# A change to a kernel

A Trainium2 kernel in raw Bass. Each change is traced through the code before it is run; then its result is given, and at the end why.

## The inputs

From the reference program:

~~~python
D_MODEL = 1024
BATCH = 1
SEQ = 512
DEPTH = 1
D_MIX = D_MODEL
ATT_HEADS = 8
ATT_HEAD_DIM = 64
ATT_WIDTH = ATT_HEADS * ATT_HEAD_DIM
DILATED_PATTERNS = ((128, 1), (512, 4), (2048, 16))
Q_BLOCK = 128
ROPE_THETA = 10000.0
GLA_HEADS = 4
GLA_KEY_DIM = 64
GLA_VAL_DIM = 128
GLA_KEY_WIDTH = GLA_HEADS * GLA_KEY_DIM
GLA_VAL_WIDTH = GLA_HEADS * GLA_VAL_DIM
GLA_GATE_RANK = 16
GLA_GATE_NORMALIZER = 16.0
GLA_CHUNK = 64
IN_SPLITS = (ATT_WIDTH, ATT_WIDTH, ATT_WIDTH, GLA_KEY_WIDTH, GLA_KEY_WIDTH,
             GLA_VAL_WIDTH, GLA_VAL_WIDTH, GLA_GATE_RANK)
D_IN = sum(IN_SPLITS)
N_EXPERTS = 32
TOP_K = 4
D_FF = D_MODEL
SWIGLU_LIMIT = 7.0
SWIGLU_ALPHA = 1.702
MOE_BLOCK = 128
NORM_EPS = 1e-6
N_MOD = 6
CHUNK = 64
D_MIX_2 = D_MODEL
D_POOL = D_MIX_2 // 2
POOL_WINDOWS = (2, 4, 8, 16)
N_POOL_GROUPS = len(POOL_WINDOWS)
POOL_GROUP = D_POOL // N_POOL_GROUPS
D_RWKV = D_MIX_2 - D_POOL
RWKV_HEAD = 64
N_RWKV_HEADS = D_RWKV // RWKV_HEAD
DECAY_LORA = 64
def setup_inputs(seed=0):
    out = dict(first_inputs(seed))
    for name, value in second_inputs(seed + 1).items():
        if name != "x":
            out[name + "_2"] = value
    return out
def setup_inputs(seed=0):
    import zlib
    import numpy as np
    out = dict(_drawn_inputs(seed))
    spreads = {}
    factors = {'b_gate_up': 6.79,
     'b_down': 8.0,
     'g_post_ffn': 3.218,
     'pool_scale_2': 3.828,
     'a0_2': 3.377,
     'k_k_2': 7.205,
     'k_a_2': 2.739,
     'gn_gain_2': 3.206,
     'gn_bias_2': 7.855}
    for name, (base, spread) in spreads.items():
        noise = np.random.default_rng([zlib.crc32(name.encode()), seed]).standard_normal(out[name].shape)
        drawn = base * np.exp(spread * noise) if base else spread * noise
        out[name] = __import__('jax').numpy.asarray(drawn.astype(out[name].dtype))
    for name, factor in factors.items():
        out[name] = (out[name] * factor).astype(out[name].dtype)
    return out
~~~

## The kernel

This version passes the check below. Parts that the changes do not touch are left out, as marked.

~~~python
from contextlib import ExitStack
import numpy as np
import concourse.bass as bass
from concourse import mybir
F32 = mybir.dt.float32
F32R = mybir.dt.float32r
I16 = mybir.dt.int16
I32 = mybir.dt.int32
U32 = mybir.dt.uint32
ALU = mybir.AluOpType
ACT = mybir.ActivationFunctionType
AX = mybir.AxisListType
P = 128
S = 512
NT = S // P
D = 1024
KT = D // P
HA, DA = 8, 64
HG, DK, DV = 4, 64, 128
RANK = 16
D_IN = 3 * HA * DA + 2 * HG * DK + 2 * HG * DV + RANK
QA, KA, VA = 0, 512, 1024
QG, KG, VG, RG, LR = 1536, 1792, 2048, 2560, 3072
NE, TOPK = 32, 4
SLOTS = 32
QUARTERS = 4
EXTRA = (S * TOPK) // (SLOTS + 1)
NO_ROW = QUARTERS * S * TOPK
TOKENS, PAIRS = 0, 1
TOKEN_ROW = NO_ROW | QUARTERS * S - 1
NBLK = NE + EXTRA
PLACES = -(-S // SLOTS)
CODES = NE * PLACES
LINE = 32
ENDS = 2 * P
TABLE = ENDS + NE + LINE
MEMORY = 229344 // 4
WARM = 40
PLACE_START = 512
CHUNK = 2048
CHUNKS = 12
EARLY = 10
UNDER_PROJ = 6
STAGED = 23
RING = 3
AHEAD_FILLED = RING - 1
AHEAD = 4
PART = CHUNK // QUARTERS
WHOLE_NUMBERS = float(2 ** 23)
GLU = PART // 2
GN_EPS = 64e-5
EPS = 1e-6
LIMIT, ALPHA = 7.0, 1.702
GLU_MAX = float(ALPHA * LIMIT / (1.0 + np.exp(-ALPHA * LIMIT)))
CH = 64
D_IN2 = 3200
NF2 = D_IN2 // P
LOG_DECAY = float(np.exp(-0.5))
WINDOWS = (2, 4, 8, 16)
MU0, W00, A00, KK0, KA0, RK0, GG0, GB0, PS0 = 0, 13, 17, 21, 25, 29, 33, 37, 41
NCOL = 45
NCOL1 = 4 * KT
BLOCK, ONES, CUM, SUF, BEFORE, CAUSAL = range(6)
IDENT = 6
NSQ = 7
KEPT = 1
LEVEL0, PAIR_GT, SAME, LT, LE = 0, 5, 6, 7, 8
NTRI = 2 * (NSQ - 1 - KEPT)
def square_constants():
    i = np.arange(P)[:, None]
    j = np.arange(P)[None, :]
    same = i // CH == j // CH
    m = np.zeros((NSQ, P, P), np.float32)
    m[IDENT] = i == j
    m[ONES] = 1.0
    m[BLOCK] = same
    m[CUM] = (same & (i <= j)) / 16.0
    m[SUF] = (same & (i > j)) / 16.0
    m[BEFORE] = i < j
    m[CAUSAL] = same & (i <= j)
    return np.ascontiguousarray(m.transpose(1, 0, 2))
def chunk_constants():
    i = np.arange(P)[:, None] % CH
    j = np.arange(CH)[None, :]
    m = np.zeros((NTRI, P, CH), np.float32)
    for n in range(5):
        s = 2 << n
        m[LEVEL0 + n] = (i // (2 * s) == j // (2 * s)) & (i // s < j // s)
    m[PAIR_GT] = (i // 2 == j // 2) & (i > j)
    m[SAME] = i == j
    m[LT] = i < j
    m[LE] = i <= j
    return np.ascontiguousarray(m.transpose(1, 0, 2))
def attention_constant():
    t = np.arange(S)[:, None]
    j = np.arange(S)[None, :]
    d = t - j
    n = sum(((d >= 0) & (d % dil == 0) & (d <= window)).astype(np.float64)
            for window, dil in ((128, 1), (512, 4), (2048, 16)))
    m = np.where(n > 0, np.log(np.maximum(n, 1)), -1e30).astype(np.float32)
    return np.ascontiguousarray(m.reshape(NT, P, S).transpose(1, 0, 2))
def rope_constant():
    half = DA // 2
    freq = (10000.0 ** (-np.arange(half, dtype=np.float32) / half)).astype(np.float32)
    ang = np.arange(S, dtype=np.float32)[:, None] * freq[None, :]
    cs = np.stack([np.cos(ang), np.sin(ang)], 1).astype(np.float32)
    both = np.stack([cs * DA ** -0.5, cs], 1)
# ... lines 108 to 117 left out
def row_constant():
    return np.ascontiguousarray((np.arange(P) // SLOTS + NO_ROW)[:, None].astype(np.float32))
# ... lines 120 to 128 left out
        self.sem, self.n = sem, 0
# ... lines 130 to 140 left out
        self.sem = lambda n: ctx.enter_context(nc.semaphore(n))
# ... lines 142 to 150 left out
        def sem(name):
            own.append(self.nc.alloc_semaphore(name))
            return own[-1]
# ... lines 154 to 164 left out
def routing(k, scope):
# ... lines 166 to 170 left out
    k.table = k.sb("table", [1, TABLE], I32, at=scope)
# ... lines 172 to 178 left out
def gather_rows(k, pool, i, code, out, at, done):
# ... lines 180 to 182 left out
    pool.indirect_dma_start(
        out=out[:], out_offset=None, in_=k.d["h2"].rearrange("t (c n) -> (t c) n", c=QUARTERS),
        in_offset=bass.IndirectOffsetOnAxis(ap=k.slot[:, at:at + 1], axis=0),
        bounds_check=QUARTERS * S - 1, oob_is_err=False).then_inc(done, 16)
# ... lines 187 to 197 left out
def combine_memory(k):
# ... lines 199 to 202 left out
    free = place(18) + 10752
# ... lines 204 to 207 left out
    k.stage2 = fixed("stage2", [P, 3, KT, P], free)
    k.gate2_back = fixed("gate2_back", [P, D], free + 3 * 4 * D)
    k.pair = fixed("diff_pooled", [P, 2, S], free + 4 * 4 * D)
    k.low_at, k.mid_at, k.z2_end = place(0), place(12), free
    k.high_at = free + 5 * 4 * D
    k.fixed = fixed
    sem = k.sem
    k.b_in = sem("b_down_in")
    k.gate2_in = sem("gate2_in")
# ... lines 217 to 225 left out
def load_x(k, sp, t):
    sp.dma_start(k.x_back[:, t, :], k.d["x_mixed"][t * P:(t + 1) * P, :]).then_inc(k.x_in[t], 16)
# ... lines 228 to 230 left out
def stage_front(k, front):
# ... lines 232 to 234 left out
    k.gate2 = k.sb("gate2", [P, D], at=front)
# ... lines 236 to 245 left out
    WB = 512
# ... lines 247 to 258 left out
    with ExitStack() as ctx:
        sb = lambda n, s, dt=F32: k.sb(n, s, dt, at=ctx)
        sem = k.stage_semaphores(ctx)
# ... lines 262 to 265 left out
        acc = sb("mod_acc", [P, 2, WB])
        gain = sb("gain", [P, D])
        table = sb("rope_table", [P, NT, 2, 2, DA // 2])
# ... lines 269 to 377 left out
        with nc.Block() as block:
            @block.sync
            def _(sp):
                sp.dma_start(col[:], d["cols_1"]).then_inc(col_in, 16)
                sp.dma_start(k.x[:], d["x"].rearrange("(t p) n -> p t n", p=P)).then_inc(x_in, 16)
                for n, (kind, j, part) in enumerate(items):
                    if (kind, j) == ("in", 3):
                        sp.dma_start(table[:], d["rope"]).then_inc(rope_in, 16)
# ... lines 386 to 533 left out
            def _(pe):
# ... lines 535 to 549 left out
                def scale_sums(half):
                    pe.wait_ge(scale_ready, half + 1)
                    out = k.bank(scale_bank[half])
                    for c in range(4):
                        mm = pe.matmul(out[:, c:c + 1], acc[:, half, c * P:(c + 1) * P], ones[:, 0:1],
                                       start=True, stop=True)
                    mm.then_inc(scale_ps, 1)
                def mod_sum(b):
# ... lines 558 to 562 left out
                    pe.matmul(k.bank(0), ones, acc[:, b % 2, :], start=True, stop=True).then_inc(mod_ps, 1)
# ... lines 564 to 690 left out
            def _(dve):
# ... lines 692 to 711 left out
                def scale_products(half, part):
                    products(items.index(("scale", half, part)), acc[:, half, :], None)
                    if part:
                        dve.sem_inc(scale_ready, 1)
                def row_products(b):
# ... lines 717 to 720 left out
                    for part in range(2):
                        products(items.index(("row", b, part)), acc[:, b % 2, :],
# ... lines 723 to 761 left out
                def rotate(t):
                    dve.wait_ge(proj_done, NT + t + 1)
                    x = k.proj[:, t, 0:2 * S].rearrange("p (h two n) -> p h two n", two=2, n=DA // 2)
                    cs = [table[:, t, :, c, :].unsqueeze(2).broadcast_to([P, 2, HA, DA // 2]) for c in range(2)]
# ... lines 766 to 815 left out
                dve.tensor_tensor(k.gate2[:], k.mod[:, 3, :], gain[:], ALU.mult)
# ... lines 817 to 839 left out
        sem = k.stage_semaphores(ctx)
# ... lines 841 to 1095 left out
def stage_router(k, front):
    nc, d = k.nc, k.d
    with ExitStack() as ctx:
        sb = lambda n, s, dt=F32: k.sb(n, s, dt, at=ctx)
        sem = k.stage_semaphores(ctx)
# ... lines 1101 to 1156 left out
        with nc.Block() as block:
            @block.sync
            def _(sp):
# ... lines 1160 to 1165 left out
                sp.dma_start(d["gate2"], k.gate2[0:1, :]).then_inc(gate2_out, 16)
# ... lines 1167 to 1341 left out
            def _(dve):
# ... lines 1343 to 1433 left out
                dve.tensor_scalar(k.table[:, ENDS:ENDS + NE], cnt[0:1, 1, :], -1.0, None, ALU.add)
                dve.tensor_copy(k.table[:, TABLE - 1:TABLE], cnt[0:1, 1, NE - 1:NE])
                dve.tensor_scalar(k.table[:, TABLE - 2:TABLE - 1], cnt[0:1, 1, NE - 1:NE], -1.0, None, ALU.add)
# ... lines 1437 to 1444 left out
                dve.tensor_copy(k.table[:, 0:2 * P], k.bank(5)[0:1, 0:2 * P])
# ... lines 1446 to 1449 left out
def stage_experts(k, ctx):
# ... lines 1451 to 1453 left out
    sem = k.stage_semaphores(ctx)
# ... lines 1455 to 1490 left out
    lin_ready = sem("lin_ready")
    glu_ready = sem("glu_ready")
    hidden_ready = sem("hidden_ready")
    turned_ps = sem("hidden_turned_ps")
    hT_ready = sem("hiddenT_ready")
    y_read = sem("expert_y_read")
    y_due = sem("expert_y_due")
    y_free = sem("expert_y_free")
    y_seen = sem("expert_y_seen")
    scatter_ready = sem("scatter_ready")
    y_out = sem("expert_y_out")
    last_out = k.last_out
    gate_diff = sem("gate_diff")
    gate_exp = sem("gate_exp")
    def units_on(eng):
        return eng.value_load(k.table[0:1, TABLE - 1:TABLE], min_val=NE, max_val=NBLK)
    def expert_on(eng, i):
        return eng.value_load(k.table[0:1, bass.ds(i, 1)], min_val=0, max_val=NE - 1)
    def after(eng, sem, n):
        if not isinstance(n, int) or n > 0:
            eng.wait_ge(sem, n)
    def staged(i, e, c, first, size):
        at = (e * CHUNKS + c) % STAGED * CHUNK + first
        return staging[:, bass.ds(at, size)]
    def filled(eng, i, pos):
        eng.wait_ge(act_filled, i * CHUNKS + (pos + 1))
        eng.wait_ge(dve_filled, i * CHUNKS + (pos + 1))
    def sync(sp):
        up = lambda e, q: d["w_gate_up"][(e * KT + q) * P:(e * KT + q + 1) * P, :]
        down = lambda e, m: d["w_down"][(e * 4 + m) * P:(e * 4 + m + 1) * P, :]
        def free(c, last):
            if c < KT:
                sp.wait_ge(chunk_done, last * CHUNKS + (c + 1))
            else:
                sp.wait_ge(chunk_done, last * CHUNKS + (CHUNKS + c + 1))
        def arrived(m):
            sp.wait_ge(raw_in[m % STAGED], 16 * (m // STAGED + 1))
            sp.sem_inc(chunk_in, 1)
        for m in range(RING):
            arrived(m)
        for c in range(QUARTERS):
            sp.dma_start(raw_bias[c * NE:(c + 1) * NE, :], d["b_gate_up"][:, c * PART:(c + 1) * PART]
                         ).then_inc(bias_in, 16)
        sp.dma_start(quarter[:], d["quarters"]).then_inc(quarter_in, 16)
        for m in range(RING, EARLY - AHEAD):
            arrived(m)
        for m in range(EARLY, NE * CHUNKS):
            e, c = m // CHUNKS, m % CHUNKS
            old = m - STAGED
            if old >= 0:
                if old % CHUNKS == 0 or old == 0:
                    of = old // CHUNKS
                    last = sp.value_load(k.table[0:1, ENDS + of:ENDS + of + 1], min_val=0, max_val=NBLK - 1)
                free(old % CHUNKS, last)
            sp.dma_start(staging[:, m % STAGED * CHUNK:(m % STAGED + 1) * CHUNK],
                         up(e, c) if c < KT else down(e, c - KT)).then_inc(raw_in[m % STAGED], 16)
            arrived(m - AHEAD)
        free(KT - 1, last)
        rest = iter(range(NE * CHUNKS - AHEAD, NE * CHUNKS))
        arrived(next(rest))
        for m in range(3):
            sp.dma_start(b_down_rows(k)[m * NE:(m + 1) * NE, :], d["b_down"]).then_inc(k.b_in, 16)
        arrived(next(rest))
        load_slice(k, sp, 0)
        arrived(next(rest))
        sp.dma_start(k.gate2_back[:], row(d["gate2"])).then_inc(k.gate2_in, 16)
        arrived(next(rest))
        sp.dma_start(flat(k.pair[:]), row(d["norm_gain_2"][0:1, :])).then_inc(k.gain_in, 16)
        load_slice(k, sp, 1)
        last = sp.value_load(k.table[0:1, ENDS + NE - 1:ENDS + NE], min_val=0, max_val=NBLK - 1)
        free(KT - 1, last)
        for t in range(2):
            load_x(k, sp, t)
    def gpsimd(pool):
        units = units_on(pool)
        chain = k.pool_chain.on(pool)
        def slot_list(i):
            code = pool.value_load(k.table[0:1, bass.ds(i + P, 1)], min_val=0, max_val=CODES - 1)
            return bass.ds(code, 1)
        def gather(i, out, at, done):
            gather_rows(k, pool, i, slot_list(i), out, at, done)
        def find_rows(n, at):
            pool.tensor_copy(k.slot[:, at:at + 1], k.lists[:, PAIRS, slot_list(n)]).then_inc(scatter_ready, 1)
        def scatter_rows(src, at, done):
            pool.sem_inc(y_seen, 1)
            pool.indirect_dma_start(
                out=d["expert_rows"].rearrange("r (c n) -> (r c) n", c=QUARTERS),
                out_offset=bass.IndirectOffsetOnAxis(ap=k.slot[:, at:at + 1], axis=0), in_=src[:], in_offset=None,
                bounds_check=NO_ROW - 1, oob_is_err=False).then_inc(done, 16)
        def move_rows(i):
            pool.wait_ge(rows_in, 16 * i - 16)
            pool.wait_ge(rows_ps, i)
            pool.sem_inc(rows_free, 1)
            pool.tensor_copy(rows[:], landing[:]).then_inc(rows_here, 1)
            pool.wait_ge(rows_here, i - 1)
            pool.sem_inc(rows_moved, 1)
        def store_rows(n):
            after(pool, y_out, 16 * n)
            pool.sem_inc(y_due, 1)
            find_rows(n, 3)
            pool.wait_ge(y_read, n + 1)
            pool.sem_inc(y_due, 1)
            pool.tensor_copy(leaving[:], y[:]).then_inc(y_free, 1)
            pool.wait_ge(scatter_ready, n + 1)
            pool.wait_ge(y_free, n + 2)
            scatter_rows(leaving, 3, y_out)
        for tile in (rows, landing):
            chain(pool.memset(tile[:], 0.0))
        gather(1, rows, 2, second_in)
        gather(2, landing, 0, rows_in)
        move_rows(2)
        gather(3, landing, 0, rows_in)
        pool.sem_inc(y_free, 1)
        move_rows(3)
        gather(4, landing, 0, rows_in)
        store_rows(0)
        with pool.Fori(2, units) as i:
            move_rows(i + 2)
            gather(i + 3, landing, 0, rows_in)
            store_rows(i - 1)
        end = pool.value_load(k.table[0:1, TABLE - 2:TABLE - 1], min_val=NE - 1, max_val=NBLK - 1)
        find_rows(end, 4)
        pool.wait_ge(scatter_ready, end + 1)
        pool.wait_ge(y_read, end + 1)
        scatter_rows(y, 4, last_out)
        pool.wait_ge(rows_in, 16 * units + 16)
        pool.wait_ge(y_out, 16 * end)
        pool.sem_inc(k.over, 1)
    def tensor(pe):
        ident = k.ident[:]
        for _ in range(4):
            pe.matmul(k.bank(3)[:, 0:P], ident, ident, start=True, stop=True)
        units = units_on(pe)
        def turn_rows(i, src=rows):
            if isinstance(i, int) and i < 2:
                pe.wait_ge((k.first_in, second_in)[i], 16)
            else:
                pe.wait_ge(rows_here, i - 1)
            after(pe, rowsT_ready, i)
            for b in range(2):
                mm = pe.transpose(k.bank(6)[:, b * P:(b + 1) * P], src[:, b * P:(b + 1) * P], ident)
            mm.then_inc(rows_ps, 1)
        def add_bias(i):
            pe.wait_ge(pick_ready, i + 1)
            first = not (isinstance(i, int) and i == 0)
            if first:
                pe.wait_ge(lin_ready, i)
                pe.wait_ge(glu_ready, i)
            for part in range(2):
                mm = pe.matmul(k.bank(0), pick[:], bias[:, part, :], start=first and part == 0,
                               stop=not first and part == 1, skip_group_check=True)
            mm.then_inc(pick_used, 1)
        def up(i, e, qs=range(KT)):
            first = isinstance(i, int) and i == 0
            for q in qs:
                if q == 0:
                    pe.wait_ge(rowsT_ready, i + 1)
                filled(pe, i, q)
# ... lines 1649 to 1692 left out
        end = pe.value_load(k.table[0:1, TABLE - 2:TABLE - 1], min_val=NE - 1, max_val=NBLK - 1)
# ... lines 1694 to 1698 left out
    def scalar(act):
# ... lines 1700 to 1714 left out
        def rows_turned(i, done):
            act.wait_ge(rows_ps, i + 1)
            after(act, chunk_done, done)
            act.activation(rowsT[:].rearrange("p b n -> p (b n)"), k.bank(6)[:, 0:2 * P], ACT.Copy
                           ).then_inc(rowsT_ready, 1)
        def read_y(n, done):
            act.wait_ge(chunk_done, done)
# ... lines 1722 to 1760 left out
        end = act.value_load(k.table[0:1, TABLE - 2:TABLE - 1], min_val=NE - 1, max_val=NBLK - 1)
        read_y(end, units * CHUNKS + CHUNKS)
    def vector(dve):
        chain = k.dve_chain.on(dve)
# ... lines 1765 to 1828 left out
        choices = NT * TOPK
        spare = (NE - 1) * CHUNKS - 1
        scratch = staging[:, spare % STAGED * CHUNK:spare % STAGED * CHUNK + choices * NE]
# ... lines 1832 to 1862 left out
def stage_second(k, experts):
    nc, d = k.nc, k.d
    k.sq = k.fixed("sq_back", [P, NSQ - 1, P], k.mid_at)
    k.x, k.gate2, mixer = k.x_back, k.gate2_back, k.mixer
    k.silu_b, k.beta, k.rho, k.bonus, k.v_tok = (
        mixer[:, n].rearrange("p (a s) -> p a s", a=4) for n in (0, 2, 3, 4, 5))
    k.alpha = mixer[:, 1].rearrange("p (c a n) -> p c a n", a=4, n=CH)
    chunks = lambda ap: ap.rearrange("p (c n) -> p c n", n=CH)
    z2 = k.z2
    part = lambda f: z2[:, f:f + 4, 1:S + 1]
    k.y_pool = part(U_A)
    k.kappa = part(K_F)
    r, key, v = part(R_F), part(K_F), part(V_F)
    tiles = FEATURE_ORDER
    arrival = {f: n for n, f in enumerate(tiles)}
    rate, kk, root, cum = k.silu_b, k.bonus, k.v_tok, k.beta
    key_rate = k.rho
    spent = z2[:].rearrange("p f n -> p (f n)")
    at = lambda f, size: spent[:, f * (S + 1):f * (S + 1) + size]
    choices = [mixer[:, 2 * t:2 * t + 2].rearrange("p a (b n) -> p (a b) n", b=2) for t in range(NT - 1)]
    choices.append(at(K_F - 4, TOPK * D).rearrange("p (c n) -> p c n", c=TOPK))
    b_down = b_down_rows(k)
    gate_split = at(G_A, NT * 3 * NE).rearrange("p (t m e) -> p t m e", t=NT, m=3)
    ON_PE = (2, 3, 2, 3)
    diag = at(V_F + 2, sum(ON_PE) * P).rearrange("p (m n) -> p m n", n=P)
    diag_of = lambda t, c: diag[:, sum(ON_PE[:t]) + c, :]
    with ExitStack() as ctx:
        sb = lambda n, s, dt=F32: k.sb(n, s, dt, at=ctx)
        sem = k.stage_semaphores(ctx)
        at_high = k.high_at
        def sb(n, shape, dt=F32):
            nonlocal at_high
            size = -(-4 * int(np.prod(shape[1:])) // LINE) * LINE
            at_high += size
            return k.fixed(n, shape, at_high - size, dt)
        stage, pair = k.stage2, k.pair
        hT = k.fixed("h3T", [P, 2, KT, S], k.low_at, F32R)
        sums = k.fixed("sums", [P, 2, 16 + S], k.mid_at + 4 * (NSQ - 1) * P)
        sigw = sb("sigw", [P, 4, S])
        keep = sb("keep", [P, S])
        w_hi = sb("w_in_2_hi", [P, NW, KT, P], F32R)
        w_lo = sb("w_in_2_lo", [P, NW, KT, P], F32R)
        diff, pooled = pair[:, 0], pair[:, 1]
        w_pool = sb("w_pool", [P, 4, P])
        w_lora = sb("w_lora", [P, 4 * P])
        inv = sb("pool_inv", [P, 4, 16])
        sumsq = sb("s2_sumsq", [P, NT])
        rstd = sb("s2_rstd", [P, NT])
        one_less = sb("one_less", [P, 4])
        grow = sigw
        gain = flat(pair[:])
        acc = flat(sigw[:]).rearrange("p (a n) -> p a n", a=2)
        b_split = w_hi[0:3 * NE, NW - 1].rearrange("p k n -> p (k n)")
        gateT = w_lo[0:3 * NE, NW - 1].rearrange("p k n -> p (k n)")[:, 0:S]
        acc_sumsq = sb("acc_sumsq", [P, NT])
        acc_rstd = sb("acc_rstd", [P, NT])
        k.cols = sb("cols", [P, 2 * LINE])
        k.last = sb("last_decay", [P, 4, NCH])
        h = lambda t: z2[:, 2 * t:2 * t + 2, 1:S + 1]
        small_in = sem("s2_small_in")
        tri_in = sem("tri_in")
        lora_in = sem("lora_in")
        w_high = sem("s2_w_high")
        w_ready = sem("s2_w_ready")
        stage_in, b_in, gate2_in, gain_in, x_in = k.stage_in, k.b_in, k.gate2_in, k.gain_in, k.x_in
        choice_in = [[sem(f"choice_in{t}_{half}") for half in range(2)] for t in range(NT)]
        b_high = sem("b_down_high")
        b_ready = sem("b_down_split")
        gate_ready = sem("gate_split_ready")
        gateT_ps = sem("gateT_ps")
        gateT_ready = sem("gateT_ready")
        diag_ready = sem("diag_ready")
        choice_ps = sem("choice_ps")
        acc_ready = sem("acc_ready")
        acc_root = sem("acc_root")
        x_ready = sem("x2_ready")
        x_root = sem("x2_root")
        h_ready = sem("s2_h_ready")
        h_ps = sem("s2_h_ps")
        hT_high = sem("s2_hT_high")
        hT_ready = sem("s2_hT_ready")
        z_ps = sem("z_ps")
        z_ready = sem("z_ready")
        mixed = sem("z_mixed")
        pooled_ready = sem("pooled_ready")
        side_ps = sem("side_ps")
        v_copied = sem("v_copied")
        constants = sem("s2_constants")
        tanh_ready = sem("tanh_ready")
        rate_ready = sem("rate_ready")
        key_rate_ready = sem("key_rate_ready")
        sigw_ready = sem("sigw_ready")
        kk_ready = sem("kk_ready")
        square_ready = sem("square_ready")
        norm_clamped = sem("norm_clamped")
        norm_root = sem("norm_root")
        kk_normed = sem("kk_normed")
        cum_ready = sem("cum_ready")
        prev_ready = sem("prev_ready")
        kappa_ready = sem("kappa_ready")
        decay_ready = sem("decay_ready")
        beta_ready = sem("beta_ready")
        alpha_ready = sem("alpha_ready")
        pair_ready = sem("rk_ready")
        pool_scaled = sem("pool_scaled")
        RATE, SIGW, NORM, POOL, VTURN, BONUS = 0, 4, 8, 12, 16, 20
        side_bank = lambda i: k.bank(4 + i % 4)
        with nc.Block() as block:
            @block.sync
            def _(sp):
                experts.sync(sp)
                def load_choices(t):
                    chosen = d["expert_rows"].rearrange("(c p) n -> p c n", c=TOPK)[t * P:(t + 1) * P]
                    for half in range(2):
                        sp.dma_start(choices[t][:, 2 * half:2 * half + 2, :], chosen[:, 2 * half:2 * half + 2, :]
                                     ).then_inc(choice_in[t][half], 16)
                sp.wait_ge(k.last_out, 16)
                sp.wait_ge(k.over, 2)
                load_choices(0)
                load_choices(1)
                load_x(k, sp, 2)
                load_choices(2)
                load_x(k, sp, 3)
                load_choices(3)
                sp.dma_start(k.cols[:, 0:NCOL], d["cols"]).then_inc(small_in, 16)
                load_slice(k, sp, 2)
                sp.dma_start(k.sq[:, BLOCK, :], d["square"][:, BLOCK, :]).then_inc(tri_in, 16)
                sp.dma_start(flat(k.sq[:, KEPT:, :]), d["tri"].rearrange("p m n -> p (m n)")).then_inc(tri_in, 16)
                sp.dma_start(inv[:], d["pool_inverse"]).then_inc(small_in, 16)
                sp.dma_start(w_pool[:], d["pool_w_2"].rearrange("g c n -> c g n")).then_inc(small_in, 16)
                sp.dma_start(w_lora[0:64, :], d["w_up_2"]).then_inc(lora_in, 16)
                sp.dma_start(w_lora[64:128, :], d["a_up_2"]).then_inc(lora_in, 16)
                for n in range(3, NF2):
                    sp.wait_ge(w_ready, n - 2)
                    load_slice(k, sp, n)
            @block.tensor
            def _(pe):
                experts.tensor(pe)
                pe.wait_ge(k.over, 2)
                def low_rank(i, j, rows):
                    pe.matmul(side_bank(i), w_lora[rows, j * P:(j + 1) * P], z2[rows, LR_F, 1:S + 1],
                              start=True, stop=True).then_inc(side_ps, 1)
                def by_block(i, src):
                    pe.wait_ge(tri_in, 32)
                    pe.matmul(side_bank(i), k.sq[:, BLOCK, :], src, start=True, stop=True).then_inc(side_ps, 1)
                def turn_v(t):
                    pe.wait_ge(pool_scaled, t + 1)
                    for j in range(4):
                        mm = pe.transpose(side_bank(VTURN + t)[:, j * P:(j + 1) * P],
                                          v[:, j, t * P:(t + 1) * P], k.ident[:])
                    mm.then_inc(side_ps, 1)
                def keep_clock(n):
                    for _ in range(n):
                        pe.matmul(k.bank(5)[:, 0:P], k.ident[:], k.ident[:], start=True, stop=True)
                def weigh(t):
                    out = k.pp[t % 2]
                    if t >= 2:
                        pe.wait_ge(acc_ready, t - 1)
                    for n in range(2):
                        pe.matmul(out[:, n * 512:(n + 1) * 512], gateT[:, t * P:(t + 1) * P],
                                  b_split[:, n * 512:(n + 1) * 512], start=True, stop=False)
                    pe.wait_ge(diag_ready, sum(ON_PE[:t + 1]))
                    if t == 0:
                        keep_clock(WARM)
                    for c in range(ON_PE[t]):
                        if c % 2 == 0:
                            pe.wait_ge(choice_in[t][c // 2], 16)
                        for n in range(2):
                            mm = pe.matmul(out[:, n * 512:(n + 1) * 512], diag_of(t, c),
                                           choices[t][:, c, n * 512:(n + 1) * 512], start=False,
                                           stop=(c == ON_PE[t] - 1))
                    mm.then_inc(choice_ps, 1)
                def turn_h(t):
                    pe.wait_ge(h_ready, t + 1)
                    for q in range(KT):
                        if t and q % 4 == 0:
                            pe.wait_ge(hT_ready, 2 * t - 1 + q // 4)
                        mm = pe.transpose(k.bank(6 + q // 4)[:, (q % 4) * P:(q % 4 + 1) * P],
                                          h(t)[:, q // 4, (q % 4) * P:(q % 4 + 1) * P], k.ident[:])
                        if q % 4 == 3:
                            mm.then_inc(h_ps, 1)
                def project(n, tokens):
                    pe.wait_ge(w_ready, n + 1)
                    for q in range(KT):
                        for a, w, b in ((0, w_hi, 0), (1, w_hi, 1), (2, w_lo, 0)):
                            mm = pe.matmul(k.bank(n % 4)[:, tokens], w[:, n % NW, q, :], hT[:, b, q, tokens],
                                           start=(q == 0 and a == 0), stop=(q == KT - 1 and a == 2))
                    return mm
                def project_ahead(n):
                    pe.wait_ge(acc_ready, 3)
                    pe.wait_ge(hT_ready, NT)
                    project(n, slice(0, S // 2))
                pe.wait_ge(gate_ready, 1)
# ... lines 2056 to 2108 left out
            def _(act):
# ... lines 2110 to 2112 left out
                def acc_norm(t):
                    act.wait_ge(acc_ready, t + 1)
                    chain(act.activation(choices[t][:, 3, :], acc[:, t % 2, :], ACT.Square,
# ... lines 2116 to 2135 left out
                def sigmoid(out, i, c, done):
                    act.wait_ge(side_ps, i + 1)
                    act.activation(out, side_bank(i), ACT.Sigmoid, bias=k.cols[:, c:c + 1]).then_inc(done, 1)
# ... lines 2139 to 2146 left out
                        act.activation(gateT, k.bank(4)[0:3 * NE, :], ACT.Copy).then_inc(gateT_ready, 1)
                high(0)
                high(1)
                acc_norm(0)
                x_norm(0)
                for t in range(1, NT):
                    acc_norm(t)
                    x_norm(t)
                    h_high(t - 1)
                h_high(NT - 1)
                high(2)
                for n, f in enumerate(tiles):
                    act.wait_ge(z_ps, n + 1)
                    if f == G_B:
                        act.wait_ge(beta_ready, 4)
                    out = k.silu_b[:, f - G_B, :] if f >= G_B else z2[:, f, 1:S + 1]
                    act.activation(out, k.bank(n % 4), ACT.Silu if f >= G_B or G_A <= f < G_A + 4
                                   else ACT.Copy).then_inc(z_ready, 1)
                    if n + 3 < NF2:
                        high(n + 3)
                    if n == 1:
                        act.wait_ge(mixed, 1)
                        act.activation(z2[0:64, LR_F, 1:S + 1], z2[0:64, LR_F, 1:S + 1], ACT.Tanh
                                       ).then_inc(tanh_ready, 1)
                    if n == 2:
                        for j in range(4):
                            sigmoid(rate[:, j, :], RATE + j, A00 + j, rate_ready)
                    if n == 4:
                        for j in range(4):
                            sigmoid(sigw[:, j, :], SIGW + j, W00 + j, sigw_ready)
                    if 2 <= n < 6:
                        j = n - 2
                        act.wait_ge(kk_ready, j + 1)
                        act.activation(root[:, j, :], kk[:, j, :], ACT.Square).then_inc(square_ready, 1)
                    if n == 6:
                        act.wait_ge(constants, 1)
                        for j in range(4):
                            act.activation(key_rate[:, j, :], rate[:, j, :], ACT.Identity,
                                           scale=k.cols[:, KA0 + j:KA0 + j + 1], bias=one_less[:, j:j + 1]
                                           ).then_inc(key_rate_ready, 1)
                    if n == 9:
                        act.wait_ge(norm_clamped, 4)
                        act.activation(root[:], root[:], ACT.Sqrt).then_inc(norm_root, 1)
                    if n == 10:
                        act.wait_ge(cum_ready, 4)
                        act.wait_ge(prev_ready, 4)
                        act.activation(grow[:], cum[:], ACT.Exp, scale=LOG_DECAY).then_inc(decay_ready, 1)
                    if n == 11:
                        act.activation(k.alpha[:], k.alpha[:], ACT.Exp, scale=-LOG_DECAY).then_inc(decay_ready, 1)
                    if n == 12:
                        act.wait_ge(kappa_ready, 4)
                        act.activation(k.rho[:], cum[:], ACT.Exp, scale=-LOG_DECAY).then_inc(decay_ready, 1)
                    if n in POOL_AT:
                        g = POOL_AT.index(n)
                        act.wait_ge(side_ps, POOL + g + 1)
                        act.activation(k.y_pool[:, g, :], side_bank(POOL + g), ACT.Copy,
                                       scale=k.cols[:, PS0 + g:PS0 + g + 1]).then_inc(pool_scaled, 1)
                    if n == V_TURN_AT:
                        act.wait_ge(kk_normed, 4)
                        for t in range(NT):
                            act.wait_ge(side_ps, VTURN + t + 1)
                            act.activation(k.v_tok[:, t, :], side_bank(VTURN + t), ACT.Copy).then_inc(v_copied, 1)
            @block.gpsimd
            def _(pool):
                experts.gpsimd(pool)
                pool.wait_ge(k.over, 2)
                chain = k.pool_chain.on(pool)
                chain(pool.memset(sums[:], 0.0))
                pool.wait_ge(small_in, 48)
                for g, w in enumerate(WINDOWS):
                    u = z2[:, U_A + g, 1:S + 1]
                    pool.wait_ge(z_ready, arrival[U_A + g] + 1)
                    chain(pool.tensor_copy(sums[:, 0, 16:], u))
                    for n in range(g + 1):
                        s = 1 << n
                        chain(pool.tensor_tensor(sums[:, (n + 1) % 2, 16:], sums[:, n % 2, 16:],
                                                 sums[:, n % 2, 16 - s:16 + S - s], ALU.add))
                    src = sums[:, (g + 1) % 2, 16:]
                    if g:
                        pool.wait_ge(side_ps, POOL + g)
                    pool.tensor_scalar(pooled[:, 16:], src[:, 16:], 1.0 / w, None, ALU.mult)
                    chain(pool.tensor_tensor(pooled[:, 0:16], src[:, 0:16], inv[:, g, :], ALU.mult))
                    pool.tensor_tensor(pooled[:], pooled[:], u, ALU.subtract).then_inc(pooled_ready, 1)
                    pool.wait_ge(pooled_ready, g + 1)
                pool.wait_ge(pair_ready, 4)
                pool.wait_ge(decay_ready, 3)
                chain(pool.tensor_copy(k.last[:], k.rho[:, :, CH - 1:S:CH]))
                for j in range(4):
                    pool.tensor_tensor(k.kappa[:, j, :], k.kappa[:, j, :], grow[:, j, :], ALU.mult)
                for j in range(4):
                    ins = pool.tensor_tensor(k.rho[:, j, :], k.rho[:, j, :], r[:, j, :], ALU.mult)
                chain(ins)
            @block.vector
            def _(dve):
                experts.vector(dve)
                dve.wait_ge(k.over, 2)
                chain = k.dve_chain.on(dve)
                col = lambda c, j: k.cols[:, c + j:c + j + 1]
                def low(n):
                    dve.wait_ge(w_high, n + 1)
                    dve.tensor_tensor(w_lo[:, n % NW], stage[:, n % 3], w_hi[:, n % NW].bitcast(F32),
                                      ALU.subtract).then_inc(w_ready, 1)
                def add_choices(t):
                    a = acc[:, t % 2, :]
                    dve.wait_ge(choice_ps, t + 1)
                    dve.wait_ge(choice_in[t][1], 16)
                    before = k.pp[t % 2][:, :]
                    if ON_PE[t] == 2:
                        chain(dve.scalar_tensor_tensor(a, choices[t][:, 2, :], k.gates[:, t, 2:3], before,
                                                       ALU.mult, ALU.add))
                        before = a
                    dve.scalar_tensor_tensor(a, choices[t][:, 3, :], k.gates[:, t, 3:4], before, ALU.mult, ALU.add
                                             ).then_inc(acc_ready, 1)
                    dve.wait_ge(acc_ready, t + 1)
                    if t == 0:
                        dve.wait_ge(gate2_in, 16)
                    chain(dve.tensor_tensor(choices[t][:, 2, :], a, k.gate2[:], ALU.mult))
                def add_acc(t):
                    dve.wait_ge(acc_root, t + 1)
                    chain(dve.reciprocal(acc_rstd[:, t:t + 1], acc_rstd[:, t:t + 1]))
                    dve.wait_ge(x_in[t], 16)
                    dve.scalar_tensor_tensor(k.x[:, t, :], choices[t][:, 2, :], acc_rstd[:, t:t + 1],
                                             k.x[:, t, :], ALU.mult, ALU.add).then_inc(x_ready, 1)
                def h_low(t):
                    for part in range(2):
                        dve.wait_ge(hT_high, 2 * t + part + 1)
                        own = (slice(4 * part, 4 * part + 4), slice(t * P, (t + 1) * P))
                        dve.tensor_tensor(hT[:, 1, own[0], own[1]],
                                          k.bank(6 + part).rearrange("p (a b) -> p a b", b=P),
                                          hT[:, 0, own[0], own[1]].bitcast(F32), ALU.subtract
                                          ).then_inc(hT_ready, 1)
                def make_h(t):
                    two = lambda ap: ap.rearrange("p (a n) -> p a n", a=2)
                    dve.wait_ge(x_root, t + 1)
                    chain(dve.reciprocal(rstd[:, t:t + 1], rstd[:, t:t + 1]))
                    if t == 0:
                        dve.wait_ge(gain_in, 16)
                    dve.wait_ge(x_ready, t + 1)
                    dve.scalar_tensor_tensor(h(t), two(k.x[:, t, :]), rstd[:, t:t + 1], two(gain), ALU.mult,
                                             ALU.mult).then_inc(h_ready, 1)
                def mix(n, f):
                    dve.wait_ge(z_ready, n + 1)
                    chain(dve.tensor_tensor(diff[:], z2[:, f, 0:S], z2[:, f, 1:S + 1], ALU.subtract))
                    c = MU0 + f - R_F
                    ins = dve.scalar_tensor_tensor(z2[:, f, 1:S + 1], diff[:], k.cols[:, c:c + 1],
                                                   z2[:, f, 1:S + 1], ALU.mult, ALU.add)
                    ins.then_inc(mixed, 1)
                    dve.wait_ge(mixed, n + 1 if n < 9 else n - 3)
                def decay(j):
                    dve.wait_ge(sigw_ready, j + 1)
                    dve.tensor_tensor_scan(cum[:, j, :], keep[:], sigw[:, j, :], 0.0, ALU.mult,
                                           ALU.add).then_inc(cum_ready, 1)
                    dve.wait_ge(cum_ready, j + 1)
                    dve.tensor_tensor(k.alpha[:, :, j, :], chunks(cum[:, j, :]), chunks(sigw[:, j, :]), ALU.subtract
                                      ).then_inc(prev_ready, 1)
                def clamp(j):
                    dve.wait_ge(side_ps, NORM + j + 1)
                    dve.tensor_scalar(root[:, j, :], side_bank(NORM + j), 1e-24, None, ALU.max
                                      ).then_inc(norm_clamped, 1)
                def normalise(j):
                    dve.wait_ge(norm_root, 1)
                    chain(dve.reciprocal(root[:, j, :], root[:, j, :]))
                    dve.tensor_tensor(kk[:, j, :], kk[:, j, :], root[:, j, :], ALU.mult).then_inc(kk_normed, 1)
                def finish_kappa(j):
                    dve.wait_ge(key_rate_ready, j + 1)
                    dve.tensor_tensor(k.kappa[:, j, :], key[:, j, :], key_rate[:, j, :], ALU.mult
                                      ).then_inc(kappa_ready, 1)
                def finish_kk(j):
                    dve.wait_ge(kk_normed, j + 1)
                    dve.wait_ge(decay_ready, 3)
                    chain(dve.tensor_tensor(k.beta[:, j, :], kk[:, j, :], rate[:, j, :], ALU.mult))
                    dve.tensor_tensor(k.beta[:, j, :], k.beta[:, j, :], grow[:, j, :], ALU.mult
                                      ).then_inc(beta_ready, 1)
                    dve.scalar_tensor_tensor(k.alpha[:, :, j, :], chunks(kk[:, j, :]), -1.0, k.alpha[:, :, j, :], ALU.mult,
                                             ALU.mult).then_inc(alpha_ready, 1)
                gate_high = gate_split[:, :, 0, :].bitcast(F32R)
                dve.tensor_copy(gate_high, k.gate_e[:])
                chain(dve.tensor_copy(gate_split[:, :, 2, :].bitcast(F32R), k.gate_e[:]))
                dve.tensor_tensor(gate_split[:, :, 1, :], k.gate_e[:], gate_split[:, :, 0, :], ALU.subtract
                                  ).then_inc(gate_ready, 1)
                dve.wait_ge(b_high, 1)
                rest = slice(2 * NE, 3 * NE)
                dve.tensor_tensor(b_split[rest, :], b_down[rest, :], b_split[rest, :].bitcast(F32), ALU.subtract
                                  ).then_inc(b_ready, 1)
                low(0)
                low(1)
                add_choices(0)
                for t in range(NT):
# ... lines 2335 to 2386 left out
def stage_rwkv(k):
# ... lines 2388 to 2391 left out
    with ExitStack() as ctx:
# ... lines 2393 to 2398 left out
        sem = k.stage_semaphores(ctx)
# ... lines 2400 to 2497 left out
        with nc.Block() as block:
# ... lines 2499 to 2767 left out
            def _(dve):
# ... lines 2769 to 2851 left out
                for c in range(NCH):
# ... lines 2853 to 2859 left out
                    dve.tensor_tensor(state[:], state[:], k.last[:, :, c:c + 1].broadcast_to([P, 4, CH]),
# ... lines 2861 to 2912 left out
def kernel(**inputs):
# ... lines 2914 to 2944 left out
    for n, v in arrays.items():
        v = np.ascontiguousarray(v)
        sent["in_" + n] = v
        dram[n] = nc.dram_tensor("in_" + n, v.shape, mybir.dt.from_np(v.dtype), kind="ExternalInput").ap()
    dram["out"] = nc.dram_tensor("out", [S, D], F32, kind="ExternalOutput").ap()
    dram["h2"] = nc.dram_tensor("h2_rows", [S, D], F32, kind="Internal").ap()
    dram["expert_rows"] = nc.dram_tensor("expert_rows", [S * TOPK, D], F32, kind="Internal").ap()
    dram["x_mixed"] = nc.dram_tensor("x_mixed", [S, D], F32, kind="Internal").ap()
    dram["gate2"] = nc.dram_tensor("gate2_row", [1, D], F32, kind="Internal").ap()
# ... lines 2954 to 2956 left out
~~~

## The check

Each version is built for the chip and then run in the instruction-level simulator with its race detector on. The run must end, and the outputs must be finite and agree with the reference within bounds. A version can fail by a data race, a semaphore race, a deadlock, NaN or inf, wrong values, a read of memory that it has not written, or a refusal by the build. The simulator fills memory that was never written with NaN and refuses most reads of bytes that still belong to an earlier tile. The race detector takes semaphore waits and drains, with what follows from them, as order. Queue order serves between TensorE's matmuls and transposes, except in the row-tile case below; on another engine it does not order a compute instruction's write after an earlier compute instruction's read, whatever the distance. It also counts as data races, when nothing orders them, two engines on one PSUM bank and 32-partition quadrant, reads included; two matmuls from different row tiles of one tiling mode into one bank and quadrant; and two Pool instructions in which different Q7 cores both read or both write the same 16 partitions, the cores being counted from each operand's start partition. A wait on an engine's compute instruction covers its earlier compute instructions. Most reads of SBUF or PSUM bytes last written under another tensor's name are refused, padding included.

## Change 1, to the kernel above

~~~diff
--- before.py
+++ after.py
@@ -1576,7 +1576,7 @@
             pool.indirect_dma_start(
                 out=d["expert_rows"].rearrange("r (c n) -> (r c) n", c=QUARTERS),
                 out_offset=bass.IndirectOffsetOnAxis(ap=k.slot[:, at:at + 1], axis=0), in_=src[:], in_offset=None,
-                bounds_check=NO_ROW - 1, oob_is_err=False).then_inc(done, 16)
+                bounds_check=NO_ROW - 1, oob_is_err=False, compute_op=ALU.add).then_inc(done, 16)
         def move_rows(i):
             pool.wait_ge(rows_in, 16 * i - 16)
             pool.wait_ge(rows_ps, i)
~~~

### Trace

1. The diff has one hunk, in `scatter_rows`. It adds `compute_op=ALU.add` to the Pool `indirect_dma_start` that sends `src` to `d["expert_rows"]`. The buffers touched are `expert_rows` in DRAM (now source as well as destination), `leaving` or `y` in SBUF, and the offsets `k.slot[:, 3:4]` and `k.slot[:, 4:5]`. Semaphores `y_out` and `last_out` keep their increments of 16. Shapes and bounds are unchanged.

2. Is the operand legal on its queue? The issuing engine is `pool`, so this is a software-generated DMA. The Trainium skill's DMA page ties per-element accumulate to exactly that path. The destination is F32 by `nc.dram_tensor("expert_rows", [S * TOPK, D], F32, kind="Internal")`; it is DRAM, not PSUM. The dtype of `y` and `leaving` is declared in lines left out. Nothing printed gives the build a reason to refuse.

3. Shapes: S * TOPK = 512 * 4 = 2048 rows of D = 1024. The view "r (c n) -> (r c) n" with c = 4 gives 8192 rows of 256. `NO_ROW` = 4 * 512 * 4 = 8192, and `bounds_check=NO_ROW - 1` = 8191 is the last row. A padding slot at 8192 or above is dropped because `oob_is_err=False`. The operation changes none of this, so no address leaves the tensor.

4. Are destination rows repeated within one DMA, where accumulate would lose an addend? The view divides one pair's row into four quarters, and the row constant `np.arange(P) // SLOTS + NO_ROW` carries the quarter number 0 to 3 over 128 partitions. The 32 slots of a block with real pairs then name distinct rows; padding falls at or above 8192. The routing lines that fill `k.lists` are left out. On the printed layout each pair has its own row, which `load_choices` also expects, reading row c * 512 + token.

5. Order between scatters: `store_rows(0)` has `after(pool, y_out, 0)`, which emits no wait. The next, n = 1 at i = 2, waits for `y_out` 16; a middle n = 10 waits for 160. The last, `scatter_rows(y, 4, last_out)`, comes after `pool.wait_ge(y_read, end + 1)` and the `scatter_ready` wait, but before `pool.wait_ge(y_out, 16 * end)`. So scatter `end - 1` can still be in flight. Could the read-modify-write lose data there? Only if the two touch the same bytes; different blocks hold different pairs by step 4, so the in-bounds rows are disjoint. Whether the detector would judge a whole view instead of the rows cannot be settled from the text; the two plain writes already overlapped in time that way.

6. Order toward readers: sync waits `sp.wait_ge(k.last_out, 16)` and `sp.wait_ge(k.over, 2)` before `load_choices(0)`. Pool increments `k.over` after the `y_out` wait. Completion of both kinds of scatter is covered.

7. What does the add read the first time? Accumulation fetches the destination before writing it. The declaration of `expert_rows` says `kind="Internal"`, so no host array is sent into it; the `sent["in_" + n] = v` loop serves only the input arrays. In the printed lines its uses are the scatter, as output, and `load_choices`, as input. No printed memset, copy or DMA clears it. The `memset` loop covers `(rows, landing)` only, both in SBUF.

8. Could an earlier scatter provide a defined value? Each pair row is written by one block only, so the first access to every row in `scatter_rows` is now a read of unwritten bytes. At n = 0, row r becomes initial(r) + leaving. The simulator fills never-written memory with NaN, and NaN + finite = NaN. The same happens at n = 1, at middle blocks and at `end`.

9. Downstream: `load_choices` carries those rows to `choices[t]`. In `weigh`, `diag_of(t, c)` multiplies them on TensorE, and zero times NaN is still NaN. `add_choices` multiplies by `k.gates` and adds into `acc`, then `add_acc` adds to `k.x`. All tokens have four chosen rows, so every output row is affected.

10. Weighing: the build and waits give no earlier fault. The unordered tail of step 5 touches disjoint rows and is only a possible report. The unwritten destination is certain on every schedule. It may be reported as an unwritten read, yet since that memory holds NaN the likelier form is NaN in the data moved by the DMA. A zero-filled DRAM would let the change through, against the stated fill. Forecast: NaN.

Verdict before the run: it produces NaN or inf (chance of passing: 10 in 100).

### Result

The version produced NaN or inf.

~~~text
NonfiniteError: expert_rows has 262144 nan elements, 100%
~~~

## Trying a fix

Steps 7 and 8 found it: the add reads `expert_rows` before anything defines it. The 262144 elements equal one half of `load_choices`, 128 * 2 * 1024, all NaN. The repair must zero every row before the first scatter; `landing` is already zeroed and free until `gather(2, ...)`.

~~~diff
--- before.py
+++ after.py
@@ -1500,4 +1500,6 @@
     scatter_ready = sem("scatter_ready")
     y_out = sem("expert_y_out")
+    blank_ready = sem("blank_ready")
+    blank_out = sem("blank_out")
     last_out = k.last_out
     gate_diff = sem("gate_diff")
@@ -1529,4 +1531,8 @@
         for m in range(RING):
             arrived(m)
+        sp.wait_ge(blank_ready, 1)
+        sp.dma_start(d["expert_rows"].rearrange("(p r) (c n) -> p (r c) n", p=P, c=QUARTERS),
+                     landing[:].unsqueeze(1).broadcast_to([P, S * TOPK * QUARTERS // P, D // QUARTERS])
+                     ).then_inc(blank_out, 16)
         for c in range(QUARTERS):
             sp.dma_start(raw_bias[c * NE:(c + 1) * NE, :], d["b_gate_up"][:, c * PART:(c + 1) * PART]
@@ -1595,7 +1601,8 @@
             pool.wait_ge(y_free, n + 2)
             scatter_rows(leaving, 3, y_out)
-        for tile in (rows, landing):
-            chain(pool.memset(tile[:], 0.0))
+        chain(pool.memset(rows[:], 0.0))
+        pool.memset(landing[:], 0.0).then_inc(blank_ready, 1)
         gather(1, rows, 2, second_in)
+        pool.wait_ge(blank_out, 16)
         gather(2, landing, 0, rows_in)
         move_rows(2)
~~~

One SP transfer writes 128 * 64 * 256 zeros, the whole tensor. Pool waits for its 16 before `gather(2, ...)` overwrites `landing` and before every scatter, so each add yields 0 + value. SP waits only for a memset, so no cycle of waits appears. The remaining risks are two more semaphores, the broadcast source, which makes 512 data descriptors per engine, and `landing` being 256 F32 columns wide, which is likely but declared in left-out lines. Chance of passing: 80 in 100.

The patched version passed the check.

The pass bears out the missing starting value and the width of `landing`, which the forecast guessed from left-out lines; the patched version was not run on a chip. The patch cures the fault and keeps the add. It gives up issuing `gather(2, landing, 0, rows_in)` before the fill has landed, and holds SP's later loads behind the `blank_ready` wait. No hunk was tested alone.

## Why change 1 failed

The deciding rule joins two sources: the check's NaN fill of never-written memory, and the Trainium skill's DMA page, by which an accumulating DMA reads its destination and writes it later. Before the change the plain scatter overwrote each pair's row without reading it, so no starting value was needed.

A chip is exposed as well. The result would be initial content plus the addend, and no printed line of the failing version clears the tensor; a second execution could add to old rows. Whether a first run would find zeros was not tried.

The trace in hindsight. The forecast was right. Steps 7 and 8 decided it, and they hold. The result settles step 10's doubt over the form of the failure: it is a report of NaN in `expert_rows`. It also shows that no left-out line gives the reported rows a defined value. Step 4 rested on left-out routing lines, and step 2 on left-out tile dtypes; the run reached a NaN report, so the build did accept the operand. Step 5's overlap of the last two scatters was no claimed fault: the patched version passed with both accumulating and with those waits unchanged. Step 9's spread to every output row was not shown.

To carry over. When a DMA store is changed to accumulate, find who writes every destination byte before the first accumulate; an internal DRAM tensor that was only ever overwritten has no defined starting value.
